# PSUM bank placement of the SSM skip-column product in the start-up phase

A Trainium2 kernel in raw Bass, reviewed for correctness before it was run.

## The reference

~~~python
import math
import jax, jax.numpy as jnp
from jax import lax
import numpy as np
D_MODEL = 1024
BATCH = 1
SEQ = 512
DEPTH = 1
MEM_LEN = 256
SSM_WIDTH = 512
SSM_GROUP = 16
SSM_GROUPS = SSM_WIDTH // SSM_GROUP
SSM_STATE = 64
SSM_DT_MIN = 1e-3
SSM_DT_MAX = 1e-1
SSM_EIG_CLIP = -1e-4
N_HEADS = 16
N_KV_HEADS = 4
HEAD_DIM = 64
GQA_GROUP = N_HEADS // N_KV_HEADS
CMP_BLOCK = 32
CMP_STRIDE = 16
CMP_HIDDEN = 256
SLC_BLOCK = 64
SLC_TOP_N = 8
WINDOW = 512
Q_BLOCK = 64
SEL_BIG = 1e9
X_HEADS = 4
X_HEAD_DIM = D_MODEL // X_HEADS
D_FF = 256 * ((8 * D_MODEL + 3 * 256 - 1) // (3 * 256))
DEEPNORM_ALPHA = (2.0 * DEPTH) ** 0.25
DEEPNORM_BETA = (8.0 * DEPTH) ** -0.25
LN_EPS = 1e-5
Q_WIDTH = N_HEADS * HEAD_DIM
KV_WIDTH = 2 * N_KV_HEADS * HEAD_DIM
IN_SPLITS = (SSM_WIDTH, Q_WIDTH, KV_WIDTH, KV_WIDTH, KV_WIDTH, 3 * N_HEADS, 2 * D_MODEL)
IN_WIDTH = sum(IN_SPLITS)
kernel_name = "hybrid_s5_nsa_deepnorm_layer"
def _layer_norm(x, g, b):
    xf = x.astype(jnp.float32)
    mu = jnp.mean(xf, axis=-1, keepdims=True)
    var = jnp.mean(jnp.square(xf - mu), axis=-1, keepdims=True)
    return ((xf - mu) * lax.rsqrt(var + LN_EPS) * g + b).astype(x.dtype)
def _masked_softmax(s, mask):
    s = jnp.where(mask, s, -jnp.inf)
    m = jnp.max(s, axis=-1, keepdims=True)
    m = jnp.where(jnp.isfinite(m), m, 0.0)
    p = jnp.exp(s - m)
    return p / jnp.maximum(jnp.sum(p, axis=-1, keepdims=True), 1e-30)
def _alibi_slopes():
    h = jnp.arange(1, N_HEADS + 1, dtype=jnp.float32)
    return jnp.exp2(-8.0 * h / N_HEADS)
def _s5_branch(u, a_re, a_im, b_re, b_im, c_re, c_im, d_skip, log_dt, w_glu, b_glu, w_o):
    bsz, L, _ = u.shape
    uf = u.astype(jnp.float32)
    ug = uf.reshape(bsz, L, SSM_GROUPS, SSM_GROUP)
    lam_re = jnp.minimum(a_re.astype(jnp.float32), SSM_EIG_CLIP)
    lam_im = a_im.astype(jnp.float32)
    dt = jnp.exp(log_dt.astype(jnp.float32))[:, None]
    mag = jnp.exp(lam_re * dt)
    lb_re = mag * jnp.cos(lam_im * dt)
    lb_im = mag * jnp.sin(lam_im * dt)
    den = jnp.square(lam_re) + jnp.square(lam_im)
    nr = lb_re - 1.0
    f_re = (nr * lam_re + lb_im * lam_im) / den
    f_im = (lb_im * lam_re - nr * lam_im) / den
    br = b_re.astype(jnp.float32)
    bi = b_im.astype(jnp.float32)
    bb_re = f_re[..., None] * br - f_im[..., None] * bi
    bb_im = f_re[..., None] * bi + f_im[..., None] * br
    bu_re = jnp.einsum('blgc,gnc->blgn', ug, bb_re)
    bu_im = jnp.einsum('blgc,gnc->blgn', ug, bb_im)
    shape_a = (1, L, SSM_GROUPS, SSM_STATE)
    a_seq_re = jnp.broadcast_to(lb_re[None, None], shape_a)
    a_seq_im = jnp.broadcast_to(lb_im[None, None], shape_a)
    def combine(e1, e2):
        a1r, a1i, b1r, b1i = e1
        a2r, a2i, b2r, b2i = e2
        return (a1r * a2r - a1i * a2i,
                a1r * a2i + a1i * a2r,
                a2r * b1r - a2i * b1i + b2r,
                a2r * b1i + a2i * b1r + b2i)
    _, _, h_re, h_im = lax.associative_scan(combine, (a_seq_re, a_seq_im, bu_re, bu_im), axis=1)
    y = (jnp.einsum('blgn,gcn->blgc', h_re, c_re.astype(jnp.float32))
         - jnp.einsum('blgn,gcn->blgc', h_im, c_im.astype(jnp.float32)))
    y = y.reshape(bsz, L, SSM_WIDTH) + d_skip.astype(jnp.float32) * uf
    g = jax.nn.gelu(y)
    y = g * jax.nn.sigmoid(g @ w_glu.astype(jnp.float32) + b_glu.astype(jnp.float32))
    return y.astype(u.dtype) @ w_o
def _nsa_branch(q, kv_cmp, kv_slc, kv_win, gate_logits, cmp_pos, cmp_w1, cmp_b1, cmp_w2, w_o):
    bsz, L = q.shape[0], q.shape[1]
    n_cmp = L // CMP_STRIDE - CMP_BLOCK // CMP_STRIDE + 1
    n_slc = L // SLC_BLOCK
    n_sel = min(SLC_TOP_N, n_slc)
    scale = HEAD_DIM ** -0.5
    slopes = _alibi_slopes().reshape(N_KV_HEADS, GQA_GROUP)
    kv = jnp.moveaxis(kv_cmp, 2, 0)
    chunks = kv.reshape(2, bsz, L // CMP_STRIDE, CMP_STRIDE, N_KV_HEADS, HEAD_DIM)
    blocks = jnp.concatenate([chunks[:, :, r:r + n_cmp] for r in range(CMP_BLOCK // CMP_STRIDE)], axis=3)
    blocks = blocks + cmp_pos[:, None, None, :, None, :]
    flat = jnp.moveaxis(blocks, 3, 4).reshape(2, bsz, n_cmp, N_KV_HEADS, CMP_BLOCK * HEAD_DIM)
    hid = jax.nn.gelu(jnp.einsum('zbnhf,zfe->zbnhe', flat, cmp_w1) + cmp_b1[:, None, None, None, :])
    comp = jnp.einsum('zbnhe,zed->zbnhd', hid, cmp_w2)
    k_c, v_c = comp[0], comp[1]
    cmp_start = jnp.arange(n_cmp) * CMP_STRIDE
    cmp_end = cmp_start + CMP_BLOCK - 1
    slc_start = jnp.arange(n_slc) * SLC_BLOCK
    overlap = ((cmp_start[:, None] < slc_start[None, :] + SLC_BLOCK)
               & (cmp_end[:, None] >= slc_start[None, :])).astype(jnp.float32)
    k_s = kv_slc[:, :, 0].reshape(bsz, n_slc, SLC_BLOCK, N_KV_HEADS, HEAD_DIM).transpose(0, 3, 1, 2, 4)
    v_s = kv_slc[:, :, 1].reshape(bsz, n_slc, SLC_BLOCK, N_KV_HEADS, HEAD_DIM).transpose(0, 3, 1, 2, 4)
    pad = ((0, 0), (WINDOW, 0), (0, 0), (0, 0))
    k_w = jnp.pad(kv_win[:, :, 0], pad)
    v_w = jnp.pad(kv_win[:, :, 1], pad)
    qg = q.reshape(bsz, L, N_KV_HEADS, GQA_GROUP, HEAD_DIM)
    b_idx = jnp.arange(bsz)[:, None, None, None]
    h_idx = jnp.arange(N_KV_HEADS)[None, :, None, None]
    blk = jnp.arange(n_slc)
    in_blk = jnp.arange(SLC_BLOCK)
    win_off = jnp.arange(WINDOW + Q_BLOCK) - WINDOW
    def query_block(c):
        t0 = c * Q_BLOCK
        t = t0 + jnp.arange(Q_BLOCK)
        qc = lax.dynamic_slice_in_dim(qg, t0, Q_BLOCK, axis=1)
        s = jnp.einsum('bqhgd,bnhd->bhgqn', qc, k_c, preferred_element_type=jnp.float32) * scale
        dist = t[:, None] - cmp_end[None, :]
        s = s - slopes[:, :, None, None] * dist
        p_cmp = _masked_softmax(s, dist >= 0)
        o_cmp = jnp.einsum('bhgqn,bnhd->bqhgd', p_cmp, v_c)
        imp = jnp.einsum('bhgqn,nj->bhqj', p_cmp, overlap)
        cur = t // SLC_BLOCK
        forced = (blk[None, :] == 0) | (blk[None, :] == cur[:, None]) | (blk[None, :] == cur[:, None] - 1)
        future = blk[None, :] * SLC_BLOCK > t[:, None]
        imp = jnp.where(forced, SEL_BIG, jnp.where(future, -SEL_BIG, imp))
        _, idx = lax.top_k(imp, n_sel)
        k_sel = k_s[b_idx, h_idx, idx].reshape(bsz, N_KV_HEADS, Q_BLOCK, n_sel * SLC_BLOCK, HEAD_DIM)
        v_sel = v_s[b_idx, h_idx, idx].reshape(bsz, N_KV_HEADS, Q_BLOCK, n_sel * SLC_BLOCK, HEAD_DIM)
        s_pos = (idx[..., None] * SLC_BLOCK + in_blk).reshape(bsz, N_KV_HEADS, Q_BLOCK, n_sel * SLC_BLOCK)
        dist = t[:, None] - s_pos
        s = jnp.einsum('bqhgd,bhqsd->bhgqs', qc, k_sel, preferred_element_type=jnp.float32) * scale
        s = s - slopes[:, :, None, None] * dist[:, :, None]
        p = _masked_softmax(s, (dist >= 0)[:, :, None])
        o_slc = jnp.einsum('bhgqs,bhqsd->bqhgd', p, v_sel)
        k_wc = lax.dynamic_slice_in_dim(k_w, t0, WINDOW + Q_BLOCK, axis=1)
        v_wc = lax.dynamic_slice_in_dim(v_w, t0, WINDOW + Q_BLOCK, axis=1)
        w_pos = t0 + win_off
        dist = t[:, None] - w_pos[None, :]
        mask = (dist >= 0) & (dist < WINDOW) & (w_pos[None, :] >= 0)
        s = jnp.einsum('bqhgd,bkhd->bhgqk', qc, k_wc, preferred_element_type=jnp.float32) * scale
        s = s - slopes[:, :, None, None] * dist
        p = _masked_softmax(s, mask)
        o_win = jnp.einsum('bhgqk,bkhd->bqhgd', p, v_wc)
        return jnp.stack([o_cmp, o_slc, o_win], axis=0).astype(q.dtype)
    o = lax.map(query_block, jnp.arange(L // Q_BLOCK))
    o = jnp.moveaxis(o, 0, 2).reshape(3, bsz, L, N_HEADS, HEAD_DIM)
    g = jax.nn.sigmoid(gate_logits.astype(jnp.float32)).reshape(bsz, L, N_HEADS, 3)
    o = jnp.einsum('zblhd,blhz->blhd', o, g)
    return o.reshape(bsz, L, Q_WIDTH).astype(q.dtype) @ w_o
def _memory_cross_attention(h, mem, w_q, w_kv, w_o):
    bsz, L, _ = h.shape
    m = mem.shape[1]
    q = (h @ w_q).reshape(bsz, L, X_HEADS, X_HEAD_DIM)
    kv = (mem @ w_kv).reshape(bsz, m, 2, X_HEADS, X_HEAD_DIM)
    s = jnp.einsum('blhd,bmhd->bhlm', q, kv[:, :, 0], preferred_element_type=jnp.float32) * (X_HEAD_DIM ** -0.5)
    p = jax.nn.softmax(s, axis=-1)
    o = jnp.einsum('bhlm,bmhd->blhd', p, kv[:, :, 1]).astype(h.dtype)
    return o.reshape(bsz, L, D_MODEL) @ w_o
def _swiglu(h, w_in, w_out):
    gate, up = jnp.split(h @ w_in, 2, axis=-1)
    return (jax.nn.silu(gate) * up) @ w_out
def setup_inputs(seed: int = 0) -> dict:
    key = jax.random.key(seed)
    keys = iter(jax.random.split(key, 40))
    def nrm(shape, std):
        return std * jax.random.normal(next(keys), shape, jnp.float32)
    G, N = SSM_GROUPS, SSM_STATE
    n_idx = jnp.arange(N, dtype=jnp.float32)
    return {
        "x": nrm((BATCH, SEQ, D_MODEL), 1.0),
        "mem": nrm((BATCH, MEM_LEN, D_MODEL), 1.0),
        "ln_emb_g": 1.0 + nrm((D_MODEL,), 0.02),
        "ln_emb_b": nrm((D_MODEL,), 0.02),
        "w_in": nrm((DEPTH, D_MODEL, IN_WIDTH), D_MODEL ** -0.5),
        "ssm_a_re": -0.5 + nrm((DEPTH, G, N), 0.01),
        "ssm_a_im": jnp.pi * n_idx + nrm((DEPTH, G, N), 0.01),
        "ssm_b_re": nrm((DEPTH, G, N, SSM_GROUP), (2.0 * SSM_GROUP) ** -0.5),
        "ssm_b_im": nrm((DEPTH, G, N, SSM_GROUP), (2.0 * SSM_GROUP) ** -0.5),
        "ssm_c_re": nrm((DEPTH, G, SSM_GROUP, N), (2.0 * N) ** -0.5),
        "ssm_c_im": nrm((DEPTH, G, SSM_GROUP, N), (2.0 * N) ** -0.5),
        "ssm_d": nrm((DEPTH, SSM_WIDTH), 1.0),
        "ssm_log_dt": jax.random.uniform(next(keys), (DEPTH, G), jnp.float32,
                                         minval=math.log(SSM_DT_MIN), maxval=math.log(SSM_DT_MAX)),
        "ssm_w_glu": nrm((DEPTH, SSM_WIDTH, SSM_WIDTH), SSM_WIDTH ** -0.5),
        "ssm_b_glu": nrm((DEPTH, SSM_WIDTH), 0.01),
        "ssm_w_out": nrm((DEPTH, SSM_WIDTH, D_MODEL), SSM_WIDTH ** -0.5),
        "cmp_pos": nrm((DEPTH, 2, CMP_BLOCK, HEAD_DIM), 0.02),
        "cmp_w1": nrm((DEPTH, 2, CMP_BLOCK * HEAD_DIM, CMP_HIDDEN), (CMP_BLOCK * HEAD_DIM) ** -0.5),
        "cmp_b1": nrm((DEPTH, 2, CMP_HIDDEN), 0.01),
        "cmp_w2": nrm((DEPTH, 2, CMP_HIDDEN, HEAD_DIM), CMP_HIDDEN ** -0.5),
        "nsa_w_out": nrm((DEPTH, Q_WIDTH, D_MODEL), Q_WIDTH ** -0.5),
        "w_out": nrm((DEPTH, D_MODEL, D_MODEL), DEEPNORM_BETA * D_MODEL ** -0.5),
        "ln1_g": 1.0 + nrm((DEPTH, D_MODEL), 0.02),
        "ln1_b": nrm((DEPTH, D_MODEL), 0.02),
        "xattn_w_q": nrm((DEPTH, D_MODEL, D_MODEL), D_MODEL ** -0.5),
        "xattn_w_kv": nrm((DEPTH, D_MODEL, 2 * D_MODEL), D_MODEL ** -0.5),
        "xattn_w_o": nrm((DEPTH, D_MODEL, D_MODEL), DEEPNORM_BETA * D_MODEL ** -0.5),
        "ln2_g": 1.0 + nrm((DEPTH, D_MODEL), 0.02),
        "ln2_b": nrm((DEPTH, D_MODEL), 0.02),
        "ffn_w_in": nrm((DEPTH, D_MODEL, 2 * D_FF), D_MODEL ** -0.5),
        "ffn_w_out": nrm((DEPTH, D_FF, D_MODEL), DEEPNORM_BETA * D_FF ** -0.5),
        "ln3_g": 1.0 + nrm((DEPTH, D_MODEL), 0.02),
        "ln3_b": nrm((DEPTH, D_MODEL), 0.02),
    }
def reference(x, mem, ln_emb_g, ln_emb_b, w_in, ssm_a_re, ssm_a_im, ssm_b_re, ssm_b_im,
              ssm_c_re, ssm_c_im, ssm_d, ssm_log_dt, ssm_w_glu, ssm_b_glu, ssm_w_out,
              cmp_pos, cmp_w1, cmp_b1, cmp_w2, nsa_w_out, w_out, ln1_g, ln1_b,
              xattn_w_q, xattn_w_kv, xattn_w_o, ln2_g, ln2_b,
              ffn_w_in, ffn_w_out, ln3_g, ln3_b):
    bsz, L, _ = x.shape
    cuts = np.cumsum(IN_SPLITS)[:-1].tolist()
    h = _layer_norm(x, ln_emb_g, ln_emb_b)
    for l in range(DEPTH):
        z = h @ w_in[l]
        u, q, kv_c, kv_s, kv_w, g_nsa, g_mix = jnp.split(z, cuts, axis=-1)
        y_ssm = _s5_branch(u, ssm_a_re[l], ssm_a_im[l], ssm_b_re[l], ssm_b_im[l],
                           ssm_c_re[l], ssm_c_im[l], ssm_d[l], ssm_log_dt[l],
                           ssm_w_glu[l], ssm_b_glu[l], ssm_w_out[l])
        kv_shape = (bsz, L, 2, N_KV_HEADS, HEAD_DIM)
        y_nsa = _nsa_branch(q.reshape(bsz, L, N_HEADS, HEAD_DIM), kv_c.reshape(kv_shape),
                            kv_s.reshape(kv_shape), kv_w.reshape(kv_shape), g_nsa,
                            cmp_pos[l], cmp_w1[l], cmp_b1[l], cmp_w2[l], nsa_w_out[l])
        gate_ssm, gate_nsa = jnp.split(jax.nn.sigmoid(g_mix), 2, axis=-1)
        mixed = (gate_ssm * y_ssm + gate_nsa * y_nsa) @ w_out[l]
        h = _layer_norm(DEEPNORM_ALPHA * h + mixed, ln1_g[l], ln1_b[l])
        h = _layer_norm(DEEPNORM_ALPHA * h + _memory_cross_attention(h, mem, xattn_w_q[l], xattn_w_kv[l], xattn_w_o[l]),
                        ln2_g[l], ln2_b[l])
        h = _layer_norm(DEEPNORM_ALPHA * h + _swiglu(h, ffn_w_in[l], ffn_w_out[l]), ln3_g[l], ln3_b[l])
    return h
_drawn_inputs = setup_inputs
def setup_inputs(seed=0):
    import zlib
    import numpy as np
    out = dict(_drawn_inputs(seed))
    spreads = {}
    factors = {'ln_emb_b': 2.817,
     'ssm_a_re': 64.0,
     'ssm_a_im': 64.0,
     'ssm_b_re': 64.0,
     'ssm_b_im': 64.0,
     'ssm_c_re': 64.0,
     'ssm_c_im': 64.0,
     'ssm_log_dt': 64.0,
     'ssm_b_glu': 64.0,
     'cmp_pos': 24.276,
     'cmp_b1': 55.29,
     'ln1_g': 2.715,
     'ln1_b': 2.818,
     'ln2_g': 2.997,
     'ln3_g': 8.424,
     'ln3_b': 7.957,
     'ln2_b': 6.688}
    for name, (base, spread) in spreads.items():
        noise = np.random.default_rng([zlib.crc32(name.encode()), seed]).standard_normal(out[name].shape)
        drawn = base * np.exp(spread * noise) if base else spread * noise
        out[name] = __import__('jax').numpy.asarray(drawn.astype(out[name].dtype))
    for name, factor in factors.items():
        out[name] = (out[name] * factor).astype(out[name].dtype)
    return out
~~~

## The kernel before

This version failed with a data race:

~~~text
PsumBankConflict: PSUM bank conflict (core 0): DVE READ(bank6) and the earlier PE WRITE(bank6) both use PSUM bank 6, partitions 0-31, and nothing orders them: the earlier instruction is PE instruction #40 and engine DVE is only synchronized with PE instructions through #39. Two engines may not access one 2048-byte PSUM bank within the same 32-partition quadrant at the same time, reads included and whether or not their bytes overlap (here partitions 0-127 on PE and 0-127 on DVE): the bank is one single-ported RAM per partition and the hardware does not arbitrate. On trn2 the NEFF runs to completion and NRT reports TRAINIUM_NC_ERROR_TYPE_PSUM_COLLISION (NRT_EXEC_COMPLETED_WITH_ERR, code 1004), a colliding read can return corrupted data and a colliding Activation or DVE write is mostly dropped; measured for every pairing of a PE write, an Activation read or write and a DVE read or write in one block, clean across quadrants and across banks. Order the two with a semaphore wait, or put them on different banks. (neuron-cc's scheduler fences such pairs, in a pass concourse does not run; Tile serializes the accesses to each PSUM bank.)
Prior Instruction I-4764 :  PE Matmult wait:S[rep_ready]>=1 out=[dt.float32@bank6_set:[[512, 128], [1, 32]]] in=[dt.float32@dT_89_set:[[32, 16], [1, 32]], dt.float32@rep16_88_set:[[128, 16], [1, 128]]] start_tensor_calc=True stop_tensor_calc=True tile_size=(32, 128) tile_position=(0, 0)  update:S[dcol_done]++1
[cut]
~~~

Parts that the change does not touch are left out, as marked.

~~~python
import math
from contextlib import ExitStack
import concourse.bass as bass
from concourse import mybir
ALU = mybir.AluOpType
ACT = mybir.ActivationFunctionType
AX = mybir.AxisListType
F32 = mybir.dt.float32
F32R = mybir.dt.float32r
P = 128
D = 1024
T = 512
KT = D // P
MEM = 256
NG, GC, NS = 32, 16, 64
NGP = NG // 2
CH = 8
NCH = T // CH
NH, NKV, HD = 16, 4, 64
NCMP = 31
DFF = 2816
KF = DFF // P
XH = 4
ALPHA = 2.0 ** 0.25
EPS = 1e-5
MASKED = -1e30
MAX_FLOOR = -1e25
SLOPES = [2.0 ** (-8.0 * (h + 1) / NH) for h in range(NH)]
TWO_PI = 2 * math.pi
PI_A = 6.28125
PI_B = 0.0019340515136719
PI_C = TWO_PI - PI_A - PI_B
ROUND = 1.5 * 2.0 ** 23
C_U, C_Q, C_KVC, C_KVS, C_KVW, C_GN, C_GM = 0, 512, 1536, 2048, 2560, 3072, 3120
STAGES = [("gmixa", 4), ("u", 4), ("gmixb", 8), ("gmixc", 2), ("glu", 2), ("gmixd", 2), ("sso", 4), ("v", 4), ("kq", 16), ("nsa", 8), ("wout", 8),
          ("xk", 8), ("xv", 8), ("xq", 8), ("xo", 8), ("fin", 2 * KF), ("fout", KF)]
BLOCKS = {}
UNITS = 4 * NH * 2
SCORE_BANKS = (0, 1, 6)
LAST_ORDER = (0, 2, 4, 6, 1, 3, 5, 7)
TURN, PV = 5, 7
O_STEP = 8
CMP_SCORE, CMP_EXP, CMP_SUM, CMP_TURN, CMP_COPY = 16, 19, 21, 25, 26
# ... lines 44 to 49 left out
NBLOCKS = _at
def build(nc, I, out):
    KB = 1024
    BASE = 16512
    RG = 72 * KB
    RX = 104 * KB
    RC = 202 * KB
# ... lines 57 to 64 left out
    G = at("G", [P, 2 * KT, T], RG)
# ... lines 66 to 68 left out
    ET = at("ET", [P, 2, 8, NGP], RC + 1536)
# ... lines 70 to 75 left out
    hidb = at("hidb", [P, 4], c2 + 192)
    Dcol = at("Dcol", [P, NG], c2 + 224)
    nmax = at("nmax", [P, 8], c2 + 352)
    sums = at("sums", [P, 2, 3, NH], c2 + 384)
# ... lines 80 to 90 left out
    vrows = at("vrows", [72, P], RX + 73 * KB)
    dl = at("dl", [NG, GC], RX + 73 * KB + 512)
    posl = at("posl", [16, 2, P], RX + 74 * KB)
    rep16 = at("rep16", [GC, 8, GC], RX + 75 * KB)
    dT = at("dT", [GC, NG], RX + 75 * KB + 512)
    LP = at("LP", [P, 2, 8, NGP], RX + 89 * KB)
    LD = at("LD", [P, 2, 8, NGP], RX + 90 * KB)
    FP = at("FP", [P, 2, 8, NGP], RX + 91 * KB)
    LN = at("LN", [P, 2, 8, NGP], RX + 95 * KB)
# ... lines 100 to 106 left out
    Wst = at("Wst", [P, 2, NGP, P], RX)
    Mst = at("Mst", [P, CH, NG, GC], RX + 16 * KB)
    Ost = at("Ost", [P, 2, NGP, CH, GC], RX + 32 * KB)
    H = at("H", [P, 2, NGP, NCH + 1], RX + 48 * KB)
    Ptmp = at("Ptmp", [P, NGP, CH, GC], RX + 48 * KB)
    UT = at("UT", [P, NG, NCH], RX + 57 * KB)
    U1 = at("U1", [P, NG, 4, GC], RX + 57 * KB)
    Pw = at("Pw", [P, 2, NGP, CH, GC], RX + 65 * KB)
    Otmp = at("Otmp", [P, NGP, CH, GC], RX + 81 * KB)
    U8 = at("U8", [NCH, NG, CH, GC], RX + 81 * KB)
    st1 = at("st1", [P, 2, NGP, 8], RX + 65 * KB)
    st2 = at("st2", [P, 2, NGP, 8], RX + 66 * KB)
# ... lines 119 to 127 left out
    VA = at("VA", [P, 4, 512], RX + 32 * KB)
# ... lines 129 to 169 left out
    with ctx:
        def sem(name):
            return ctx.enter_context(nc.semaphore(name))
        bank = [ctx.enter_context(nc.psum_tensor(f"bank{i}", [P, 512], F32)) for i in range(8)]
# ... lines 174 to 188 left out
        hf0_ready = sem("hf0_ready")
        vec_turned, vec_ready, dcol_done = sem("vec_turned"), sem("vec_ready"), sem("dcol_done")
        ct_turned, ct_ready, m_zero = sem("ct_turned"), sem("ct_ready"), sem("m_zero")
        pw_ready, cbd_ready, o_ready = sem("pw_ready"), sem("cbd_ready"), sem("o_ready")
# ... lines 193 to 235 left out
        TD = {"sso": 2, "kq": 10, "nsa": 26, "wout": 34, "xk": 42, "xq": 50, "xo": 58, "fout": 66}
        TD_END = 74
# ... lines 238 to 551 left out
        def _(pool):
# ... lines 553 to 561 left out
            link(pool.iota(cdist[:, :, :], [[-P, 4], [16, 32]], base=31, channel_multiplier=-1,
                           allow_small_or_imprecise_dtypes=True))
            link(pool.affine_select(out=cdist[:, :, :], in_=cdist[:, :, :], compare_op=ALU.is_ge, fill=MASKED, base=-31,
                                    pattern=[[P, 4], [-16, 32]], channel_multiplier=1))
# ... lines 566 to 592 left out
            pool.wait_ge(hid_done, 4)
            link(pool.iota(dist[:, :], [[1, T]], base=P - T, channel_multiplier=-1, allow_small_or_imprecise_dtypes=True))
            pool.affine_select(out=dist[:, :], in_=dist[:, :], compare_op=ALU.is_ge, fill=MASKED, base=T - P,
                               pattern=[[-1, T]], channel_multiplier=1).then_inc(dist_ready, 1)
# ... lines 597 to 630 left out
        def _(dve):
# ... lines 632 to 639 left out
            dve.memset(cmax[:, :], 0.0).then_inc(tile_dve, 2)
            dve.memset(xmax[:, :], 0.0).then_inc(sf_ready, 2)
            for h in range(NH):
                half, m = slice(64 * (h % 2), 64 * (h % 2) + 64), h // 2
                dve.memset(slope_row[:, h:h + 1], SLOPES[h])
                last = dve.memset(qscale[half, m:m + 1], HD ** -0.5 / SLOPES[h])
            link(last)
            dve.wait_ge(ident_ready, 1)
            dve.tensor_copy(rep16[:, :, :], ident[0:GC, None, 0:GC].to_broadcast([GC, 8, GC])).then_inc(rep_ready, 1)
            for a in range(4):
                dve.wait_ge(x_landed[a], 16)
                for half in range(2):
                    last = dve.bn_stats(bnst[:, a, half, :], xtok[:, a, 512 * half:512 * half + 512])
            link(last)
            for a in range(4):
                last = dve.bn_aggr(bnmv[:, a, :], bnst[:, a, :, :])
            link(last)
            dve.tensor_scalar(rinv[:, :], bnmv[:, :, 1], EPS, None, ALU.add).then_inc(var0_ready, 1)
            dve.wait_ge(sd0_ready, 1)
            link(dve.reciprocal(rinv[:, :], rinv[:, :]))
            for a in range(4):
                dve.tensor_scalar(xtok[:, a, :], xtok[:, a, :], bnmv[:, a, 0:1], rinv[:, a:a + 1],
                                  ALU.subtract, ALU.mult).then_inc(xn_ready, 1)
            dve.wait_ge(vec_turned, 1)
            dve.tensor_copy(dT[:, :], bank[7][0:GC, 128:128 + NG])
            dve.tensor_copy(posT[:, :, :], bank[7][:, 160:192].rearrange("p (z r) -> p z r", z=2))
            dve.tensor_copy(vecT[:, :], bank[7][:, 0:72]).then_inc(vec_ready, 1)
            dve.wait_ge(vec_ready, 1)
            for k in range(KT):
                dve.wait_ge(h0_turned, k + 1)
                dve.tensor_scalar(hF[:, k, :], bank[2 + k % 2][:, :], vecT[:, k:k + 1], vecT[:, 8 + k:9 + k],
                                  ALU.mult, ALU.add).then_inc(hf0_ready, 1)
            v = {n: t[:, :] for n, t in sp.items()}
            dve.wait_ge(par_turned, 1)
            dve.tensor_scalar(v["are"], bank[6][:, 0:NGP], -1e-4, None, ALU.min)
            dve.tensor_copy(v["aim"], bank[6][:, NGP:2 * NGP])
            link(dve.tensor_copy(v["dt"], bank[6][:, 2 * NGP:3 * NGP]))
            tt(v["er"], v["are"], v["dt"], ALU.mult).then_inc(er_ready, 1)
            link(tt(v["th"], v["aim"], v["dt"], ALU.mult))
            link(dve.tensor_scalar(v["k"], v["th"], 1.0 / TWO_PI, ROUND, ALU.mult, ALU.add))
            link(dve.tensor_scalar(v["k"], v["k"], -ROUND, None, ALU.add))
            for part in (PI_A, PI_B, PI_C):
                link(dve.scalar_tensor_tensor(out=v["th"], in0=v["k"], scalar=-part, in1=v["th"], op0=ALU.mult, op1=ALU.add))
            dve.tensor_scalar(v["th"], v["th"], 3.1415925, -3.1415925, ALU.min, ALU.max).then_inc(angle_ready, 1)
            dve.wait_ge(sin_ready, 2)
            dve.wait_ge(mag_ready, 1)
            link(tt(v["s2"], v["s2"], v["s2"], ALU.mult))
            link(dve.tensor_scalar(v["s2"], v["s2"], -2.0, 1.0, ALU.mult, ALU.add))
            tt(LP[:, 0, 0, :], v["er"], v["s2"], ALU.mult)
            tt(v["den"], v["are"], v["are"], ALU.mult)
            tt(v["k"], v["aim"], v["aim"], ALU.mult)
            link(tt(LP[:, 1, 0, :], v["er"], v["s"], ALU.mult))
            link(tt(v["den"], v["den"], v["k"], ALU.add))
            dve.tensor_scalar(v["nr"], LP[:, 0, 0, :], -1.0, None, ALU.add)
            link(dve.reciprocal(v["den"], v["den"]))
            tt(v["a"], v["nr"], v["are"], ALU.mult)
            tt(v["b"], LP[:, 1, 0, :], v["aim"], ALU.mult)
            tt(v["c"], LP[:, 1, 0, :], v["are"], ALU.mult)
            link(tt(v["d"], v["nr"], v["aim"], ALU.mult))
            tt(v["fr"], v["a"], v["b"], ALU.add)
            link(tt(v["fi"], v["c"], v["d"], ALU.subtract))
            tt(v["fr"], v["fr"], v["den"], ALU.mult)
            link(tt(v["fi"], v["fi"], v["den"], ALU.mult))
            def cmul(dst, d0, n, a, a0, y):
                x = [a[:, ri, a0:a0 + n, :] for ri in range(2)]
                y = [part[:, None, :].to_broadcast([P, n, NGP]) for part in y]
                tt(cm[0][:, 0:n, :], x[0], y[0], ALU.mult)
                tt(cm[1][:, 0:n, :], x[1], y[1], ALU.mult)
                tt(cm[2][:, 0:n, :], x[0], y[1], ALU.mult)
                link(tt(cm[3][:, 0:n, :], x[1], y[0], ALU.mult))
                tt(dst[:, 0, d0:d0 + n, :], cm[0][:, 0:n, :], cm[1][:, 0:n, :], ALU.subtract)
                link(tt(dst[:, 1, d0:d0 + n, :], cm[2][:, 0:n, :], cm[3][:, 0:n, :], ALU.add))
            def power(t, i):
                return t[:, 0, i, :], t[:, 1, i, :]
            cmul(LP, 1, 1, LP, 0, power(LP, 0))
            cmul(LP, 2, 2, LP, 0, power(LP, 1))
            cmul(LP, 4, 4, LP, 0, power(LP, 3))
            dve.memset(LD[:, 0, 7:8, :], 1.0)
            dve.memset(LD[:, 1, 7:8, :], 0.0)
            for i in range(3):
                dve.tensor_copy(LD[:, :, 6 - i, :], LP[:, :, i, :])
            link(dve.tensor_copy(ET[:, :, 0, :], LP[:, :, 7, :]))
            cmul(LD, 0, 4, LD, 4, power(LP, 3))
            cmul(FP, 0, 8, LD, 0, (v["fr"], v["fi"]))
            cmul(ET, 1, 1, ET, 0, power(ET, 0))
            cmul(ET, 2, 2, ET, 0, power(ET, 1))
            cmul(ET, 4, 4, ET, 0, power(ET, 3))
            dve.tensor_scalar(LN[:, :, :, :], LP[:, :, :, :], -1.0, None, ALU.mult)
            dve.memset(sums[:, :, :, :], 0.0)
            dve.wait_ge(dcol_done, 1)
            dve.tensor_copy(Dcol[:, :], bank[6][:, 0:NG])
            for ri in range(2):
                dve.wait_ge(ct_turned, ri + 1)
                for q in range(2):
                    last = dve.tensor_copy(Ct[64 * q:64 * q + 64, ri, :, :], bank[4 + ri][:, :].rearrange(
                        "p (g q c) -> p q g c", q=2, c=GC)[64 * q:64 * q + 64, q])
                last.then_inc(ct_ready, 1)
            dve.wait_ge(ct_ready, 2)
            link(dve.memset(Cbd[:, :, :, :, :], 0.0))
            for q in range(2):
                rows_q = slice(64 * q, 64 * q + 64)
                dve.tensor_copy(Cbd[rows_q, 0, :, q, :], Ct[rows_q, 0, :, :])
                last = dve.tensor_scalar(Cbd[rows_q, 1, :, q, :], Ct[rows_q, 1, :, :], -1.0, None, ALU.mult)
            last.then_inc(cbd_ready, 1)
            dve.wait_ge(b_landed, 32)
            shape = [P, NGP, CH, GC]
            f = [FP[:, ri].rearrange("p s g -> p g s")[:, :, :, None].to_broadcast(shape) for ri in range(2)]
            bb = [Bt[:, ri][:, :, None, :].to_broadcast(shape) for ri in range(2)]
            for ri, (x, y, op) in enumerate(((0, 1, ALU.subtract), (1, 0, ALU.add))):
                dst = Pw[:, ri]
                tt(dst, bb[x], f[0], ALU.mult)
                link(tt(Ptmp[:, :, :, :], bb[y], f[1], ALU.mult))
                link(tt(dst, dst, Ptmp[:, :, :, :], op))
            dve.memset(nmax[:, :], 0.0).then_inc(pw_ready, 1)
            lam = [LP[:, ri].rearrange("p j g -> p g j")[:, :, :, None].to_broadcast(shape) for ri in range(2)]
            cc = [Ct[:, ri][:, :, None, :].to_broadcast(shape) for ri in range(2)]
            tt(Ost[:, 0], cc[0], lam[0], ALU.mult)
            link(tt(Ptmp[:, :, :, :], cc[1], lam[1], ALU.mult))
            tt(Ost[:, 0], Ost[:, 0], Ptmp[:, :, :, :], ALU.subtract).then_inc(o_ready, 1)
            dve.wait_ge(w_used, BLOCKS["u"] + 4)
            for r in range(4):
                last = dve.tensor_copy(U1[:, :, r, :], bank[2 + r][:, :].rearrange("p (g c) -> p g c", g=NG))
            last.then_inc(u1_ready, 1)
            skip = Ptmp[:, 0:4].rearrange("p a b c -> p (a b c)").rearrange("p (g c) -> p g c", g=NG)
            dve.wait_ge(o_ready, 2)
            link(tt(skip, Dcol[:, :, None].to_broadcast([P, NG, GC]), ident[:, None, P - GC:P].to_broadcast([P, NG, GC]),
                    ALU.mult))
            dve.wait_ge(m_built, 1)
            tt(Mst[:, 7, :, :], bank[6][:, :].rearrange("p (g c) -> p g c", g=NG), skip, ALU.add).then_inc(m7_ready, 1)
            for j in range(8):
                dve.wait_ge(wst_turned, j + 1)
                dve.tensor_copy(Wst[:, j // 4, 4 * (j % 4):4 * (j % 4) + 4, :], bank[7 - j % 2][:, :].rearrange(
                    "p (g n) -> p g n", g=4)).then_inc(wst_ready, 1)
            for j in range(4):
                dve.wait_ge(ut_turned, j + 1)
                dve.tensor_copy(UT[:, 8 * j:8 * j + 8, :], bank[2 + j][:, :].rearrange("p (g n) -> p g n", g=8)).then_inc(
                    ut_ready, 1)
            dve.memset(H[:, :, :, 0:1], 0.0)
            for j in range(4):
                dve.wait_ge(s_done, j + 1)
                last = dve.tensor_copy(H[:, j // 2, 8 * (j % 2):8 * (j % 2) + 8, 1:NCH + 1], bank[2 + j][:, :].rearrange(
                    "p (g n) -> p g n", g=8))
                last.then_inc(h_loaded, 1)
            dve.wait_ge(h_loaded, 4)
            def advance(c1, c0, n, e):
                def col(c):
                    return H[:, :, :, c:c + 8 * (n - 1) + 1:8]
                cur, prev = col(c1), col(c0)
                er = ET[:, 0, e, :][:, None, :, None].to_broadcast([P, 2, NGP, n])
                ei = ET[:, 1, e, :][:, :, None].to_broadcast([P, NGP, n])
                tt(st1[:, :, :, 0:n], prev, er, ALU.mult)
                tt(st2[:, 0, :, 0:n], prev[:, 1], ei, ALU.mult)
                link(tt(st2[:, 1, :, 0:n], prev[:, 0], ei, ALU.mult))
                link(tt(cur, cur, st1[:, :, :, 0:n], ALU.add))
                tt(cur[:, 0], cur[:, 0], st2[:, 0, :, 0:n], ALU.subtract)
                link(tt(cur[:, 1], cur[:, 1], st2[:, 1, :, 0:n], ALU.add))
            for i in range(1, 8):
                advance(1 + i, i, 8, 0)
            for s in range(1, 8):
                advance(8 * s + 8, 8 * s, 1, 7)
            for i in range(7):
                advance(9 + i, 8, 7, i)
            dve.memset(nmax[:, :], 0.0).then_inc(scan_done, 1)
            for q in range(4):
                dve.wait_ge(y_done, q + 1)
                dst = Yt[:, :, P * q:P * q + P].rearrange("p j (g e c) -> p e g j c", g=4, e=2)
                for e in range(2):
                    dve.tensor_copy(dst[:, e], bank[2 + 2 * (q % 2) + e][0:64, :].rearrange(
                        "p (g j c) -> p g j c", g=4, j=8)).then_inc(y_ready, 1)
            for ct in range(4):
                dve.wait_ge(ghi_ready, ct + 1)
                tt(gLo[:, ct, :], gF[:, ct, :], gHi[:, ct, :].bitcast(F32), ALU.subtract).then_inc(glo_ready, 1)
            for m in range(4):
                dve.wait_ge(glu_sig, m + 1)
                tt(yF[:, m, :], yF[:, m, :], gF[:, m, :], ALU.mult).then_inc(yf_ready, 1)
            for m in range(4):
                dve.wait_ge(yhi_ready, m + 1)
                tt(yLo[:, m, :], yF[:, m, :], yHi[:, m, :].bitcast(F32), ALU.subtract).then_inc(ylo_ready, 1)
            dve.wait_ge(tile_act, 2 + 16)
            for t in range(KT):
                if t % 2:
# ... lines 821 to 992 left out
            NX = 4 * XH
            for n in range(NX + 3):
                if n < NX:
                    dve.wait_ge(xs_done, n + 1)
                    dve.tensor_reduce(xmax[:, n % 4:n % 4 + 1], bank[2 + n % 2][:, 0:MEM], AX.X, ALU.max,
                                      negate=True).then_inc(xmax_ready, 1)
                a = n - 1
                if 0 <= a < NX:
# ... lines 1001 to 1010 left out
                    dve.tensor_copy(xPT[h % 2][:, :, P * qi:P * qi + P], bank[4 + c % 2][:, 0:MEM].rearrange(
                        "p (k n) -> p k n", k=2)).then_inc(xpt_ready, 1)
                if n % 4 == 2 and n >= 6:
                    xo_lo(n // 4 - 1)
            residual("xo", 2)
            centre(2)
            scale(2, 32)
            b0 = BLOCKS["fin"]
            with dve.Fori(0, KF // 2) as i:
                for t in range(2):
                    dve.wait_ge(w_used, i * 4 + (b0 + 2 * t + 2))
                    dve.wait_ge(sg_ready, i * 2 + (t + 1))
                    tt(sF[t][:, :], sg[t][:, :], bank[2 * t + 1][:, :], ALU.mult).then_inc(sf_ready, 1)
                    dve.wait_ge(shi_ready, i * 2 + (t + 1))
                    tt(sLo[:, i * 2 + t, :], sF[t][:, :], sHi[:, i * 2 + t, :].bitcast(F32), ALU.subtract).then_inc(
                        slo_ready, 1)
            for i, m in enumerate(LAST_ORDER):
                dve.wait_ge(fout_done, i + 1)
                dve.scalar_tensor_tensor(out=hF[:, m, :], in0=hF[:, m, :], scalar=ALPHA, in1=bank[m][:, :],
                                         op0=ALU.mult, op1=ALU.add).then_inc(last_ready, 1)
            dve.wait_ge(tok_turned, 1)
            for a in range(4):
                dve.bn_stats(st3[:, a, 0, :], bank[2 * a][:, :])
            for a in range(4):
                dve.wait_ge(tok_turned, a + 2)
                link(dve.bn_stats(st3[:, a, 1, :], bank[2 * a + 1][:, :]))
                link(dve.bn_aggr(mv3[:, a, :], st3[:, a, :, :]))
                dve.tensor_scalar(sd3[:, a:a + 1], mv3[:, a, 1:2], EPS, None, ALU.add).then_inc(var3_ready, 1)
            for a in range(4):
                dve.wait_ge(sd3_ready, a + 1)
                link(dve.reciprocal(sd3[:, a:a + 1], sd3[:, a:a + 1]))
                dve.tensor_scalar(shift3[:, a:a + 1], mv3[:, a, 0:1], sd3[:, a:a + 1], -1.0, ALU.mult, ALU.mult).then_inc(
                    shift3_ready, 1)
            dve.wait_ge(row3_landed, 32)
            for a in range(4):
                second = otok[a][:, 512:1024]
                link(dve.scalar_tensor_tensor(out=second, in0=bank[2 * a + 1][:, :], scalar=mv3[:, a, 0:1],
                                              in1=row3[0][:, 512:1024], op0=ALU.subtract, op1=ALU.mult))
                dve.scalar_tensor_tensor(out=second, in0=second, scalar=sd3[:, a:a + 1], in1=row3[1][:, 512:1024],
                                         op0=ALU.mult, op1=ALU.add).then_inc(out_ready[1], 1)
                dve.wait_ge(norm3_done, a + 1)
                tt(otok[a][:, 0:512], otok[a][:, 0:512], row3[0][:, 0:512], ALU.mult).then_inc(gain3_done, 1)
        @block.tensor
        def _(pe):
            def mm(o, w, a, start, stop):
                return pe.matmul(o, w, a, start=start, stop=stop)
            def mm3(o, w_hi, w_lo, a_hi, a_lo, start, stop):
                mm(o, w_hi, a_hi, start, False)
                mm(o, w_hi, a_lo, False, False)
                return mm(o, w_lo, a_hi, False, stop)
            def tile_stage(name, a_hi, a_lo, freed, base, n=T, made=None):
                b0 = BLOCKS[name]
                def tile(i, s, made):
                    pe.wait_ge(w_lo_ready, i * 2 + (b0 + s + 1))
                    pe.wait_ge(freed, i * 2 + (base + s - 1))
                    for k in range(KT):
                        if made:
                            pe.wait_ge(made[0], made[1] + k + 1)
                        w = slice(P * k, P * k + P)
                        last = mm3(bank[s][:, 0:n], whi[s][:, w], wlo[s][:, w], a_hi[:, k, :], a_lo[:, k, :],
                                   k == 0, k == KT - 1)
                    last.then_inc(w_used, 1)
                if made:
                    tile(0, 0, made)
                    tile(0, 1, None)
                with pe.Fori(int(bool(made)), dict(STAGES)[name] // 2) as i:
                    for s in range(2):
                        tile(i, s, None)
            pe.wait_ge(ident_ready, 1)
            pe.wait_ge(par_landed, 48)
            pe.wait_ge(dt_ready, 1)
            for i in range(3):
                last = pe.transpose(bank[6][:, NGP * i:NGP * i + NGP], araw[i][:, :, :].rearrange("g q n -> g (q n)"),
                                    ident[0:NGP, 0:NGP])
            last.then_inc(par_turned, 1)
            pe.wait_ge(vec_landed, 16 * 12)
            pe.transpose(bank[7][:, 0:72], vrows[:, :], ident[0:72, 0:72])
            pe.transpose(bank[7][0:GC, 128:128 + NG], dl[:, :], ident[0:NG, 0:NG])
            for z in range(2):
                last = pe.transpose(bank[7][:, 160 + 16 * z:176 + 16 * z], posl[:, z, :], ident[0:16, 0:16])
            last.then_inc(vec_turned, 1)
            pe.wait_ge(xn_ready, 4)
            for k in range(KT):
                if k >= 2:
                    pe.wait_ge(hf0_ready, k - 1)
                for a in range(4):
                    last = pe.transpose(bank[2 + k % 2][:, P * a:P * a + P], xtok[:, a, P * k:P * k + P], ident[:, :])
                last.then_inc(h0_turned, 1)
            pe.wait_ge(vec_ready, 1)
            pe.wait_ge(rep_ready, 1)
            mm(bank[6][:, 0:NG], rep16[:, :, :].rearrange("p j c -> p (j c)"), dT[:, :], True, True).then_inc(dcol_done, 1)
            pe.wait_ge(c_landed, 64)
            for ri in range(2):
                for t in range(4):
                    last = pe.transpose(bank[4 + ri][:, P * t:P * t + P], Craw[:, ri, t, :, :].rearrange("p d n -> p (d n)"),
                                        ident[:, :])
                last.then_inc(ct_turned, 1)
            tile_stage("gmixa", hHi, hLo, tile_act, 2, made=(hlo_ready, 0))
            pe.wait_ge(ct_ready, 2)
            for b in range(4):
                s = b % 2
                pe.wait_ge(w_lo_ready, BLOCKS["u"] + b + 1)
                for kk in range(2):
                    k = 2 * b + kk
                    w = slice(512 * kk, 512 * kk + 512)
                    for r in range(4):
                        a_hi, a_lo = hHi[:, k, r:T:4], hLo[:, k, r:T:4]
                        last = mm3(bank[2 + r][:, :], a_hi, a_lo, whi[s][:, w], wlo[s][:, w], k == 0, k == KT - 1)
                last.then_inc(w_used, 1)
            pe.wait_ge(pw_ready, 1)
            pe.wait_ge(cbd_ready, 1)
            for gp in range(NGP):
                for ri in range(2):
                    last = mm(bank[6][:, 2 * GC * gp:2 * GC * gp + 2 * GC], Pw[:, ri, gp].rearrange("p j c -> p (j c)"),
                              Cbd[:, ri, gp, :, :], ri == 0, ri == 1)
            last.then_inc(m_built, 1)
            pe.wait_ge(o_ready, 2)
            for j in range(8):
                if j == 1:
                    pe.wait_ge(m7_ready, 1)
                if j >= 2:
                    pe.wait_ge(wst_ready, j - 1)
                for e in range(4):
                    src = Pw[:, j // 4, 4 * (j % 4) + e].rearrange("p j c -> p (j c)")
                    last = pe.transpose(bank[7 - j % 2][:, P * e:P * e + P], src, ident[:, :])
                last.then_inc(wst_turned, 1)
            pe.wait_ge(wst_ready, 8)
            pe.wait_ge(u1_moved, 32)
            for j in range(4):
                for g in range(8 * j, 8 * j + 8):
                    last = pe.transpose(bank[2 + j][:, NCH * (g % 8):NCH * (g % 8) + NCH],
                                        U8[:, g, :, :].rearrange("p j c -> p (j c)"), ident[0:NCH, 0:NCH])
                last.then_inc(ut_turned, 1)
            pe.wait_ge(ut_ready, 4)
            for j in range(4):
                for gp in range(8 * (j % 2), 8 * (j % 2) + 8):
                    for q in range(2):
                        last = mm(bank[2 + j][64 * q:64 * q + 64, NCH * (gp % 8):NCH * (gp % 8) + NCH],
                                  Wst[:, j // 2, gp, 64 * q:64 * q + 64], UT[:, 2 * gp + q, :], True, True)
                last.then_inc(s_done, 1)
            tile_stage("gmixb", hHi, hLo, tile_act, 2 + dict(STAGES)["gmixa"])
            pe.wait_ge(scan_done, 1)
            pe.wait_ge(m_moved, 16 * (CH - 1))
            for q in range(4):
                if q >= 2:
                    pe.wait_ge(y_ready, 2 * (q - 1))
                for e in range(8):
                    g = 8 * q + e
                    gp, half = g // 2, slice(64 * (g % 2), 64 * (g % 2) + 64)
                    o = bank[2 + 2 * (q % 2) + e % 2][0:64, P * (e // 2):P * (e // 2) + P]
                    mm(o, UT[:, g, :], Mst[:, :, g, :], True, False)
                    for ri in range(2):
                        last = mm(o, H[half, ri, gp, 0:NCH], Ost[half, ri, gp].rearrange("p j c -> p (j c)"),
                                  False, ri == 1)
                last.then_inc(y_done, 1)
            pe.wait_ge(y_ready, 8)
            for ct in range(4):
                for j in range(8):
                    last = pe.transpose(bank[2 + ct][:, NCH * j:NCH * j + NCH], Yt[:, j, P * ct:P * ct + P],
                                        ident[0:NCH, 0:NCH])
                last.then_inc(yt_turned, 1)
            tile_stage("gmixc", hHi, hLo, tile_act, 2 + 12)
            pe.wait_ge(glo_ready, 4)
            for b in range(2):
                pe.wait_ge(w_lo_ready, BLOCKS["glu"] + b + 1)
                for kk in range(2):
                    for m in range(4):
                        w = slice(512 * kk + P * m, 512 * kk + P * m + P)
                        k = 2 * b + kk
                        last = mm3(bank[2 + m][:, :], whi[b][:, w], wlo[b][:, w], gHi[:, k, :], gLo[:, k, :],
                                   k == 0, k == 3)
                last.then_inc(w_used, 1)
            tile_stage("gmixd", hHi, hLo, tile_act, 2 + 14)
            pe.wait_ge(ylo_ready, 4)
            pe.wait_ge(tile_act, 2 + 16)
            for t in range(KT):
                b = BLOCKS["sso"] + t // 2
                s = b % 2
                pe.wait_ge(w_lo_ready, b + 1)
                if t >= 2:
                    pe.wait_ge(tile_dve, TD["sso"] + t - 1)
# ... lines 1192 to 1208 left out
            for a in range(4):
                for k in range(KT):
                    last = mm(bank[6][:, 48 * a:48 * a + 48], hF[:, k, P * a:P * a + P], wg[:, k, :], k == 0, k == KT - 1)
            last.then_inc(gate_done, 1)
            pe.wait_ge(xc_landed, 8 * 16)
            pe.wait_ge(pos_ready, 1)
            pe.wait_ge(v_ready, 4)
            for j in range(4):
                for r in range(16):
                    last = mm(bank[2 + j][:, 0:(NKV + 1) * NCMP], w1[:, j // 2, r, P * (j % 2):P * (j % 2) + P],
                              Xc[:, j // 2, :, 2 * r:2 * r + 16 * (NCMP - 1) + 1:16], r == 0, r == 15)
                last.then_inc(hid_done, 1)
# ... lines 1221 to 1223 left out
            for kk in range(2):
                last = mm(bank[6][:, 0:P], w2[:, 0, kk, :], hidK[:, kk, :, :], kk == 0, kk == 1)
            last.then_inc(kc_done, 1)
            for h in range(NKV):
                for kk in range(2):
                    last = mm(bank[7][:, HD * h:HD * h + HD], hidV[:, kk, h, :, :].rearrange("p g n -> p (g n)"),
                              w2[:, 1, kk, 0:HD], kk == 0, kk == 1)
            last.then_inc(vc_done, 1)
            def compressed_scores(qi):
                if qi >= 1:
                    pe.wait_ge(ptc_ready, qi)
                for m in range(8):
                    last = mm(bank[7][:, 64 * m:64 * m + 64], qT[:, m, P * qi:P * qi + P], kcT[:, m // 2, :, :], True, True)
                last.then_inc(cscore_done, 1)
            def compressed_turn(qi):
# ... lines 1239 to 1248 left out
            for u in range(UNITS + PV):
                if u < UNITS:
# ... lines 1251 to 1254 left out
                    keys = kT if kv % 2 == e else kS
                    mm(bank[SCORE_BANKS[u % 3]][:, 0:P * (qi + 1)], qT[half, m, P * qi:P * qi + P],
                       keys[half, 2 * br + kv // 2, 0:P * (qi + 1)], True, True).then_inc(score_done, 1)
                if u == 1:
                    compressed_turn(0)
# ... lines 1260 to 1265 left out
                if 0 <= v < UNITS:
# ... lines 1267 to 1271 left out
                    for kt in range(qi + 1):
                        last = mm(bank[2 + v % 2][:, P * kt:P * kt + P], Sr[v % 8][:, P * kt:P * kt + P],
                                  diag[v % 4][:, :], True, True)
                    last.then_inc(turned, 1)
                w = u - PV
                if 0 <= w < UNITS and w % 2 == 1:
# ... lines 1278 to 1284 left out
                    if br == 0:
                        pe.wait_ge(ptc_ready, qi + 1)
                        for e in range(2):
                            mm(bank[4 + w // 16 % 2][64 * e:64 * e + 64, c:c + P], Vbd[:, m // 2, (2 * m + e) % 4, :],
                               PTc[qi % 2][:, m // 2, :], True, False)
                    for kt in range(qi + 1):
                        for e in range(2):
                            last = mm(bank[4 + w // 16 % 2][64 * e:64 * e + 64, c:c + P], VA[:, kt, vcol:vcol + HD],
                                      PTr[(w - 1 + e) % 4][:, P * kt:P * kt + P], False, br == 1 and kt == qi)
                    last.then_inc(pv_done, 2)
# ... lines 1295 to 1306 left out
            def mean(n):
                pe.wait_ge(pool_const, 1)
                pe.wait_ge(hsum_ready, 9 * n)
                mm(bank[6][:, :], mean_w[:, :], hsum[:, :], True, True).then_inc(mu_ready, 1)
            def variance(n):
                for m in range(KT):
                    pe.wait_ge(sq_ready, KT * (n - 1) + m + 1)
                    last = mm(bank[7][:, :], mean_w[:, :], sq[:, m, :], m == 0, m == KT - 1)
                last.then_inc(var_done, 1)
            mean(1)
# ... lines 1317 to 1332 left out
            NX = 4 * XH
            for n in range(NX + 3):
                if n < NX:
# ... lines 1336 to 1338 left out
                    for kk in range(2):
                        last = mm(bank[2 + n % 2][:, 0:MEM], qx[:, 2 * h + kk, P * qi:P * qi + P], kxT[:, 2 * h + kk, :],
                                  kk == 0, kk == 1)
                    last.then_inc(xs_done, 1)
# ... lines 1343 to 1351 left out
                if n % 4 == 2 and n >= 6:
# ... lines 1353 to 1357 left out
                    for dt in range(2):
                        for kt in range(2):
                            c0 = 256 * h + P * dt
                            last = mm(bank[6 + dt][:, :], vx[:, kt, c0:c0 + P], xPT[h % 2][:, kt, :], kt == 0, kt == 1)
                        last.then_inc(xo_done, 1)
            pe.wait_ge(xolo_ready, KT)
# ... lines 1364 to 1367 left out
            def gate_up(i, t, made):
                pe.wait_ge(sf_ready, i * 2 + (t + 1))
                for s in range(2):
# ... lines 1371 to 1377 left out
                    last.then_inc(w_used, 1)
            gate_up(0, 0, True)
            gate_up(0, 1, False)
            with pe.Fori(1, KF // 2) as i:
# ... lines 1382 to 1398 left out
            for m in LAST_ORDER:
                w = slice(P * m, P * m + P)
                mm3(bank[m][:, :], whi[1][:, w], wlo[1][:, w], sHi[:, KF - 1, :], sLo[:, KF - 1, :], False, True).then_inc(
                    fout_done, 1)
            for m in (0, 2, 1, 3):
# ... lines 1404 to 1412 left out
_INS = ['x', 'mem', 'ln_emb_g', 'ln_emb_b', 'w_in', 'ssm_a_re', 'ssm_a_im', 'ssm_b_re', 'ssm_b_im', 'ssm_c_re',
# ... lines 1414 to 1416 left out
def kernel(**inputs):
# ... lines 1418 to 1422 left out
    for name in _INS:
        a = np.ascontiguousarray(inputs[name])
        arrays[f"in_{name}"] = a
        tensors[name] = nc.dram_tensor(f"in_{name}", a.shape, mybir.dt.from_np(a.dtype), kind="ExternalInput").ap()
    out = nc.dram_tensor("out_0", (1, T, D), F32, kind="ExternalOutput").ap()
# ... lines 1428 to 1431 left out
~~~

## The change

The S5 skip vector `ssm_d` is turned to `dT` [16, 32] and multiplied by a tiled identity `rep16`, which spreads it over all 128 partitions as `Dcol`. The change puts the [128, 32] product in PSUM bank 7 instead of bank 6, and moves the Vector copy that drains it to the same bank. Bank 6 then holds only the turned SSM parameters until Vector has read them. Bank 7 has already given up its turned vectors by the time the product is formed.

~~~diff
--- before.py
+++ after.py
@@ -726,9 +726,9 @@
             cmul(ET, 4, 4, ET, 0, power(ET, 3))
             dve.tensor_scalar(LN[:, :, :, :], LP[:, :, :, :], -1.0, None, ALU.mult)
             dve.memset(sums[:, :, :, :], 0.0)
             dve.wait_ge(dcol_done, 1)
-            dve.tensor_copy(Dcol[:, :], bank[6][:, 0:NG])
+            dve.tensor_copy(Dcol[:, :], bank[7][:, 0:NG])
             for ri in range(2):
                 dve.wait_ge(ct_turned, ri + 1)
                 for q in range(2):
                     last = dve.tensor_copy(Ct[64 * q:64 * q + 64, ri, :, :], bank[4 + ri][:, :].rearrange(
@@ -1097,9 +1097,9 @@
                     last = pe.transpose(bank[2 + k % 2][:, P * a:P * a + P], xtok[:, a, P * k:P * k + P], ident[:, :])
                 last.then_inc(h0_turned, 1)
             pe.wait_ge(vec_ready, 1)
             pe.wait_ge(rep_ready, 1)
-            mm(bank[6][:, 0:NG], rep16[:, :, :].rearrange("p j c -> p (j c)"), dT[:, :], True, True).then_inc(dcol_done, 1)
+            mm(bank[7][:, 0:NG], rep16[:, :, :].rearrange("p j c -> p (j c)"), dT[:, :], True, True).then_inc(dcol_done, 1)
             pe.wait_ge(c_landed, 64)
             for ri in range(2):
                 for t in range(4):
                     last = pe.transpose(bank[4 + ri][:, P * t:P * t + P], Craw[:, ri, t, :, :].rearrange("p d n -> p (d n)"),
~~~

## The check

The check is the build for the chip, then a run in the instruction-level simulator with its race detector on. The run must end, and the outputs must be finite and agree with the reference within bounds. The ways it can end:

A. it passes
B. a data race: two accesses to the same memory (SBUF, PSUM or DRAM) that nothing orders, a PSUM bank conflict among them
C. a semaphore race: a wait that different increments can meet, or an increment or clear that is not ordered with a wait and can change what the wait sees
D. deadlock or hang: instructions wait on each other for ever, whether the build finds the cycle, the simulator stops, or the run times out
E. NaN or inf turns up in an output or on the way
F. wrong values: finite, but they differ from the reference by more than the check allows
G. a read of memory that was never written or still holds another tile's data, or an access out of bounds
H. the build refuses the kernel: no space, an operand or instruction that the hardware rules do not allow, or a check of the builder such as low-precision accumulation
I. the chip stops the program with an error

## The review, before the run

**The reported conflict.** PE issues 3 parameter transposes, 4 vector transposes and 32 `xtok` transposes, which makes 39. The product is therefore instruction #40. DVE's wait on PE that reaches furthest before it reads `v["are"]` from bank 6 is `dve.wait_ge(h0_turned, k + 1)` with k = 7, and that covers #39. In the old version the product wrote bank 6 columns 0:32 while DVE could still read the parameters there. With the product in bank 7, the next PE write to bank 6 is the `m_built` group. That group follows `pe.wait_ge(pw_ready, 1)`, which DVE raises long after the parameter reads. Closed.

**Bank 7, earlier contents.** PE writes columns 0:72, 128:160 and 160:192, then raises `vec_turned`. DVE copies out `dT`, `posT` and `vecT`, with `vec_ready` on the last copy. PE runs `pe.wait_ge(vec_ready, 1)` just before the product, so all three reads are done before bank 7 is written again. Overwriting columns 0:32 loses nothing, because `vecT` and `dT` are in SBUF by then.

**Bank 7, the product.** `start=True` overwrites, so stale accumulation bits do not matter. DVE reads it after `dve.wait_ge(dcol_done, 1)`. Meanwhile PE fills banks 4 and 5 (`ct_turned`) and banks 0 and 1 (`gmixa`). Stage `u` uses banks 2 to 5 and first waits `ct_ready` >= 2. None of these touches bank 7.

**Bank 7, the next writer.** This is the `Pw` transpose with j = 0 into `bank[7 - j % 2]`. PE has passed `ct_ready` >= 2 and `pw_ready` >= 1 by then. DVE raises both after the `Dcol` copy in program order. At j = 1 bank 6 is guarded by `m7_ready`, and from j = 2 on by `wst_ready`.

**Both sides of the edit.** Writer and reader both name `bank[7][:, 0:NG]`. No other visible line expects `Dcol` in bank 6. The later bank 6 read, `tt(Mst[:, 7, :, :], bank[6]...)`, belongs to `m_built`.

**Deadlock.** The product needs `vec_ready` and `rep_ready`. DVE raises both before it waits on `dcol_done`. No counts changed: one increment and one wait for each of these semaphores.

**SBUF reuse.** `Pw` spans RX+65 to 81 KB and covers `rep16`, `dT`, `dl`, `vrows` and `posl`. DVE writes `Pw` only after its own `dcol_done` wait, so PE has finished with those operands. `Dcol` is read by `skip` after DVE has waited on its own `ct_ready` increments, which covers the read-after-write on one engine.

**Shapes and values.** `rep16` [16, 128] as stationary and `dT` [16, 32] as moving give [128, 32] fp32, 128 bytes per partition in one bank. Row 16j + c holds D[g, c]. The mask `ident[:, P - GC:P]` keeps rows 112 to 127, which is step 7, as `Mst[:, 7]` needs. With `ssm_log_dt` scaled by 64 the step size underflows to zero, so the SSM branch is almost all skip term. A wrong `Dcol` would show, but the layout is right.

**Least trust.** The Scalar program and the DMA queues are not shown. A late Scalar read of bank 7 for bias or position data would now meet the product. The full copies into `vecT` and `posT` make such a read unlikely. Also, the old run stopped near PE #40, so the code after it was not exercised by that run. One example is the `U8` region (RX+81 to 97 KB), which overlays `Otmp`, `LP`, `FP` and `LN`; its DMA wait cannot be seen. The visible later handoffs (`u1_ready`, `ut_ready`, `s_done`, `y_ready`) count correctly.

A 0.82, B 0.08, C 0.01, D 0.02, E 0.01, F 0.04, G 0.01, H 0.005, I 0.005

Forecast: A.

## The result

The version passed the check.

## Why

**Bank 6 is no longer shared.** The failed run names the pair: a DVE read of bank 6 against PE #40, with DVE synchronized only through #39. Before the product, PE issues 3 parameter transposes, 4 vector transposes and 8 × 4 = 32 `xtok` transposes, so the product is #40. DVE's last wait on PE before `dve.tensor_scalar(v["are"], bank[6][:, 0:NGP], ...)` that reaches furthest is `dve.wait_ge(h0_turned, k + 1)` at k = 7, which covers #39. Nothing made the product wait for the three parameter reads. In the new version the next visible PE write to bank 6 is the `m_built` group, behind `pe.wait_ge(pw_ready, 1)`. DVE raises that after those reads in its own program.

**Bank 7 is empty when the product arrives.** Its earlier contents are the turned vectors, `dT` and the position data. DVE copies out all three, and the last copy carries `.then_inc(vec_ready, 1)`. The product already needed `dT`, so `pe.wait_ge(vec_ready, 1)` already stood in front of it. That one wait now also frees the bank. No accumulation group is open in bank 7, so `start=True` there destroys no partial sum.

**Bank 7 is not written again too early.** DVE reads the product after `dve.wait_ge(dcol_done, 1)`. The `Ct` copies, and so `ct_ready`, come later in DVE order. PE passes `pe.wait_ge(ct_ready, 2)` before stage `u`, and only after that reaches the `Pw` transpose with j = 0, the next visible writer of `bank[7 - j % 2]`. In between, PE uses banks 0 and 1 for `gmixa`, 4 and 5 for `Ct`, 2 to 5 for `u`, and 6 for `m_built`.

**Slips that would have broken it (not run).**
- Moving only the PE line removes the reported pair, but DVE would copy `bank[6][:, 0:NG]`. Those 32 columns hold the turned real and imaginary eigenvalue parts. The result would be finite and wrong.
- Moving only the DVE line leaves PE #40 on bank 6, so the reported conflict stays.
- Bank 4 would have failed. The `Ct` transposes write it right after the product, behind only `pe.wait_ge(c_landed, 64)`, which does not order them after the `Dcol` read.
- Bank 2 or 3 would have met DVE's last reads of those banks for `hF`, since PE does not wait for the final `hf0_ready` counts before the product.

**What the evidence settles.** The two runs differ in these two lines only, and the conflict is gone. The Scalar program and the DMA queues are left out above, so their order cannot be read here. The pass shows that the detector found no unordered access there in this run.

**What it does not settle.** `ssm_log_dt` lies in about [-6.9, -2.3] and is multiplied by 64, so `dt` is at most exp(-147), which is zero in fp32. Then `lb_re` is 1, `lb_im` is 0 and both `f` terms are 0. What enters the GELU of the SSM branch reduces to the skip term. The outputs therefore depend on `Dcol`, but they say little about the values in `Pw`, `Wst` or the scan.

## On a chip

The detector checks the order of PSUM accesses by bank and quadrant, which is the guard that the Trainium skill's page "PSUM — Partial Sum Buffer" asks for, and the visible uses of bank 7 around the product satisfy it through `vec_ready`, `dcol_done` and `ct_ready` in the code. Nothing shown is a run on a chip, so the absence of error 1004 there, the chip's arithmetic, and the timing are open.

## The review in hindsight

The forecast was right. The deciding step was to follow bank 7 both ways from the product. Backward, all three copies finish before `pe.wait_ge(vec_ready, 1)`. Forward, the `Dcol` copy precedes `ct_ready`, which PE waits for before the j = 0 `Pw` transpose. Counting PE to #40 and matching it with "through #39" confirmed that the old cause was understood; the two traces of bank 7 were what showed that it had not merely moved elsewhere in the visible code. Checking that writer and reader changed together closed one wrong-value route.

Two small flaws are real. The review says "one increment and one wait for each of these semaphores", but in the lines shown `vec_ready` is waited on twice, by DVE and by PE. This is harmless, because each waits for the same single increment and no line shown clears it.

It also saw that the step size underflows and called the branch "almost all skip term". With `dt` zero the input terms vanish, so what enters the GELU is the skip term alone. The review used this only to say that a wrong `Dcol` would show, and did not add that value errors in the scan path would mostly stay hidden.

The Scalar program was rightly left as the least trusted place, since its lines are left out above; the pass found no conflict there.

## What to carry to other kernels

When a PSUM bank conflict is cured by moving a result to another bank, find, for every engine, the last accesses before and the next accesses after in the new bank, reads included, and name what orders each. A good candidate is a bank whose emptying the producer already waits for, as with `vec_ready` here; its next user must still be checked. Change writer and reader together: moving only the writer can silence the race report and leave a wrong read. Guard by bank and 32-partition quadrant, not by columns, as the Trainium skill's page "PSUM — Partial Sum Buffer" states.
